# A change to a kernel

A Trainium2 kernel in raw Bass. Each change is traced through the code before it is run; then its result is given, and at the end why.

## The inputs

From the reference program:

~~~python
D_MODEL = 1024
BATCH = 1
SEQ = 128
DEPTH = 2
DEC_BATCH = 1
DEC_SEQ = 512
PAST_LEN = 128
GRID_W = 64
MIX_W = D_MODEL
N_HEADS = 4
QK_DIM = 64
V_DIM = 2 * QK_DIM
ATTN_W = N_HEADS * V_DIM
F_GROUPS = 4
F_CH = (MIX_W - ATTN_W) // F_GROUPS
FOURIER_W = F_GROUPS * F_CH
QK_W = N_HEADS * 2 * QK_DIM
IN_W = 2 * QK_W + ATTN_W + FOURIER_W
ROPE_THETA = 10000.0
Q_BLOCK = 128
D_FF = 2816
N_EXPERTS = 8
TOP_K = 2
D_FF_E = 1024
N_DENSE = (DEPTH + 1) // 2
N_MOE = DEPTH // 2
N_MOD = 6
EPS = 1e-6
kernel_name = "hybrid_diffattn_fnet_prefix_dit_step"
_drawn_inputs = setup_inputs
def setup_inputs(seed: int = 0) -> dict:
    key = jax.random.key(seed)
    ks = jax.random.split(key, 24)
    D = D_MODEL
    def nrm(k, shape, s):
        return jax.random.normal(k, shape, jnp.float32) * s
    return {
        "x_prompt": nrm(ks[0], (BATCH, SEQ, D), 1.0),
        "x_sample": nrm(ks[1], (DEC_BATCH, DEC_SEQ, D), 1.0),
        "cache_k": nrm(ks[2], (DEC_BATCH, DEPTH, PAST_LEN, N_HEADS, 2, QK_DIM), 1.0),
        "cache_v": nrm(ks[3], (DEC_BATCH, DEPTH, PAST_LEN, N_HEADS, V_DIM), 1.0),
        "c": nrm(ks[4], (DEC_BATCH, D), 1.0),
        "c_ctx": nrm(ks[5], (D,), 1.0),
        "g_attn_pre": 1.0 + nrm(ks[6], (DEPTH, D), 0.05),
        "g_attn_post": 1.0 + nrm(ks[7], (DEPTH, D), 0.05),
        "g_ffn_pre": 1.0 + nrm(ks[8], (DEPTH, D), 0.05),
        "g_ffn_post": 1.0 + nrm(ks[9], (DEPTH, D), 0.05),
        "w_ada": nrm(ks[10], (DEPTH, D, N_MOD * D), 0.5 * D ** -0.5),
        "b_ada": nrm(ks[11], (DEPTH, N_MOD * D), 0.01),
        "w_in": nrm(ks[12], (DEPTH, D, IN_W), D ** -0.5),
        "lam_params": nrm(ks[13], (DEPTH, 4, QK_DIM), 0.1),
        "g_subln": 1.0 + nrm(ks[14], (DEPTH, V_DIM), 0.05),
        "w_fnet": nrm(ks[15], (DEPTH, F_GROUPS, F_CH, F_CH), F_CH ** -0.5),
        "w_out": nrm(ks[16], (DEPTH, MIX_W, D), MIX_W ** -0.5),
        "w_gate": nrm(ks[17], (N_DENSE, D, D_FF), D ** -0.5),
        "w_up": nrm(ks[18], (N_DENSE, D, D_FF), D ** -0.5),
        "w_down": nrm(ks[19], (N_DENSE, D_FF, D), D_FF ** -0.5),
        "w_router": nrm(ks[20], (N_MOE, D, N_EXPERTS), D ** -0.5),
        "e_gate": nrm(ks[21], (N_MOE, N_EXPERTS, D, D_FF_E), D ** -0.5),
        "e_up": nrm(ks[22], (N_MOE, N_EXPERTS, D, D_FF_E), D ** -0.5),
        "e_down": nrm(ks[23], (N_MOE, N_EXPERTS, D_FF_E, D), D_FF_E ** -0.5),
    }
def setup_inputs(seed=0):
    import zlib
    import numpy as np
    out = dict(_drawn_inputs(seed))
    spreads = {}
    factors = {}
    for name, (base, spread) in spreads.items():
        noise = np.random.default_rng([zlib.crc32(name.encode()), seed]).standard_normal(out[name].shape)
        drawn = base * np.exp(spread * noise) if base else spread * noise
        out[name] = __import__('jax').numpy.asarray(drawn.astype(out[name].dtype))
    for name, factor in factors.items():
        out[name] = (out[name] * factor).astype(out[name].dtype)
    return out
~~~

## The kernel

This version passes the check below. Parts that the changes do not touch are left out, as marked.

~~~python
import math
from contextlib import ExitStack
import numpy as np
import concourse.bass as bass
from concourse import mybir
from concourse.alu_op_type import AluOpType as ALU
F32 = mybir.dt.float32
F32R = mybir.dt.float32r
U32 = mybir.dt.uint32
I32 = mybir.dt.int32
ACT = mybir.ActivationFunctionType
AX = mybir.AxisListType
D = 1024
KC = D // 128
L = 2
T_LAT, T_CTX, PAST = 512, 128, 128
T = T_LAT + T_CTX
NT = T // 128
# ... lines 19 to 22 left out
RING = 3
FIRST = 8
# ... lines 25 to 37 left out
ADA_STEPS = ((1, 1, 1, 1, 2), (1, 1, 1, 1, 0))
SH_A, SC_A, GT_A, SH_F, SC_F, GT_F = range(6)
V_BADA, V_GAPRE, V_GAPOST, V_GFPRE, V_GFPOST, V_C, V_CTX, V_SUB = 0, 48, 56, 64, 72, 80, 88, 96
def plan_units():
    units = [("ada", 0, u) for u in range(FIRST)]
# ... lines 43 to 57 left out
def stat_no(l, kind, t=0):
    if kind == "pre_a" and l == 0:
# ... lines 60 to 62 left out
    base = {"post_a": 6 + 21 * l, "pre_f": 6 + 21 * l, "post_f": 16 + 21 * l, "pre_a": 16}[kind]
# ... lines 64 to 68 left out
def stat_col(l, kind, t=0):
    return l * 40 + {"pre_a": 0, "sub": 20, "post_a": 5, "pre_f": 10, "post_f": 15}[kind] + t
# ... lines 71 to 85 left out
        before, k = self.total[b], self.per.get(b, 0) if self.i is not None else 0
# ... lines 87 to 89 left out
def build(nc, dram, out):
# ... lines 91 to 93 left out
    with ExitStack() as ctx:
# ... lines 95 to 104 left out
        x = sb("x", [128, NT, D])
# ... lines 106 to 108 left out
        y_h = at("y_h", [128, 2, D], F32R, x_off + 6144)
# ... lines 110 to 115 left out
        junk = at("junk", [128, NT, D], F32, act_off)
        o_all = at("o_all", [128, NT, H * V], F32, act_off + half_kc)
        probs = at("probs", [128, 2, 2, T], F32, act_off + 3 * half_kc)
        o_sq = at("o_sq", [128, NT, H * V], F32, act_off + 3 * half_kc)
        eacc = at("eacc", [128, NT, D], F32, act_off)
        xg = at("xg", [128, KC, 2, SLOTS], F32R, act_off + 20480)
        y_l = [at("y_l0", [128, D], F32R, act_off + 36864), at("y_l1", [128, D], F32R, x_off + 14336)]
# ... lines 123 to 132 left out
        aT = at("aT", [128, 2, T], F32, m_off + 45056)
# ... lines 134 to 140 left out
        acc = at("acc", [128, NT, D], F32, m_off + 25600)
        z = at("z", [128, NT, D], F32, m_off + 25600)
        ht_h = at("ht_h", [128, NT, D], F32R, m_off)
        ht_l = at("ht_l", [128, NT, D], F32R, m_off + 20480)
        junk2 = at("junk2", [128, NT, D], F32, m_off)
# ... lines 146 to 148 left out
        gate_bc = sb("gate_bc", [128, 2, D])
# ... lines 150 to 154 left out
        ident, rot, c128, s128 = (consts[:, 128 * i:128 * (i + 1)] for i in range(4))
# ... lines 156 to 163 left out
        vcol = sb("vcol", [128, L, 128])
        modc = sb("modc", [128, L, 48, 2])
        mulc = sb("mulc", [128, 2 * L, KC, 2])
# ... lines 167 to 213 left out
        x_wait = nc.dram_tensor("x_wait", (128, NT, D), F32, kind="Internal").ap()
        assert top[0] <= nc.sbuf_usable_end, top[0]
        ps = ctx.enter_context(nc.psum_tensor("ps", [128, 8 * BANK], F32))
        def bank(b, lo, hi):
            return ps[:, b * BANK + lo:b * BANK + hi]
# ... lines 219 to 224 left out
        bank_full = [sem(f"bank_full{b}") for b in range(8)]
        bank_free = [sem(f"bank_free{b}") for b in range(8)]
        params_landed, x_landed = sem("params_landed"), sem("x_landed")
# ... lines 228 to 232 left out
        arow_ready, mod_ready, mul_ready = sem("arow_ready"), sem("mod_ready"), sem("mul_ready")
        ssq_ready, rstd_ready = sem("ssq_ready"), sem("rstd_ready")
        z_ready = sem("z_ready")
        nrm_v_ready, nrm_h_ready, hn_ready = sem("nrm_v_ready"), sem("nrm_h_ready"), sem("hn_ready")
        q_out, k_out, f_out, v_out = sem("q_out"), sem("k_out"), sem("f_out"), sem("v_out")
        rope_ready = sem("rope_ready")
        nmax_ready, exp_ready, a_ready, aT_ready = sem("nmax_ready"), sem("exp_ready"), sem("a_ready"), sem("aT_ready")
# ... lines 240 to 256 left out
        dve_step = sem("dve_step")
# ... lines 258 to 261 left out
        def low_made(eng, n):
            if n < FIRST and n % 2 == 0:
# ... lines 264 to 267 left out
        def _(pe):
            mm = nc.tensor.matmul
            def fill(key, b):
                before = fills.next(key, b)
                if not (isinstance(before, int) and before == 0):
                    pe.wait_ge(bank_free[b], before)
# ... lines 274 to 286 left out
            def ada(n, b=7):
# ... lines 288 to 290 left out
                fill(("ada_row", l, u), b)
# ... lines 292 to 295 left out
                last.then_inc(bank_full[b], 1)
            def ada_turn(n, b=7):
                _, l, u = units[n]
                pe.wait_ge(arow_ready, l * 24 + u + 1)
                fill(("ada_col", l, u), b)
# ... lines 301 to 303 left out
                last.then_inc(bank_full[b], 1)
            def turn_norm(l, kind, product):
# ... lines 306 to 308 left out
                def turn(c):
                    b = 4 + 2 * (c % 2)
                    fill(("turn", m, c), b)
                    for t in range(NT):
                        last = nc.tensor.transpose(bank(b, t * 128, (t + 1) * 128), z[:, t, c * 128:(c + 1) * 128], ident)
                    last.then_inc(bank_full[b], 1)
# ... lines 315 to 323 left out
            def first_products(n, keys):
                def product(k):
                    if k == 0:
                        pe.wait_ge(wl_ready, n + 1)
                        fill(keys[0], 0)
                        fill(keys[1], 2)
                    for j, b in ((0, 0), (1, 2)):
# ... lines 331 to 333 left out
                        if k == KC - 1:
                            last.then_inc(bank_full[b], 1)
                return product
            def router_products(k):
                if k == 0:
                    fill(("router",), 0)
# ... lines 340 to 343 left out
                if k == KC - 1:
                    last.then_inc(bank_full[0], 1)
            def proj_in(l):
                for u in range(1, 6):
                    n = unit_no["in", l, u]
                    pe.wait_ge(wl_ready, n + 1)
                    for j in range(2):
                        c = 2 * u + j
                        b = 2 * (c % 4)
                        fill(("in", l, c), b)
                        three([bank(b, 0, HALF), bank(b + 1, 0, HALF)],
                              lambda w, k, j=j: w[:, k * COLS + j * 128:k * COLS + j * 128 + 128],
                              [(0, HALF), (HALF, T)], n % RING, range(KC)).then_inc(bank_full[b], 1)
                all_read()
                for c in range(2 * H):
                    pe.wait_ge(q_out if c % 2 == 0 else k_out, H * l + c // 2 + 1)
                    fill(("rot", l, c), c)
                    mm(bank(c, 0, T_LAT), rot, (qT if c % 2 == 0 else kT)[:, c // 2, 0:T_LAT],
                       start=True, stop=True).then_inc(bank_full[c], 1)
                for u in range(6, 8):
                    n = unit_no["in", l, u]
                    pe.wait_ge(wl_ready, n + 1)
                    for t in range(NT):
                        b = (5 * (u - 6) + t) % 8
                        fill(("val", l, u - 6, t), b)
                        for k in range(KC):
                            for i, (xp, w) in enumerate(((hn_h, wh), (hn_h, wl), (hn_l, wh))):
                                last = mm(bank(b, 0, COLS), xp[:, k, t * 128:(t + 1) * 128],
                                          w[n % RING][:, k * COLS:(k + 1) * COLS],
                                          start=(k == 0 and i == 0), stop=(k == KC - 1 and i == 2))
                        last.then_inc(bank_full[b], 1)
                all_read()
            def attention(l):
                n = unit_no["in", l, 7] + 1
                pe.wait_ge(v_out, 2 * NT * (l + 1))
# ... lines 379 to 394 stand in the diff
                                  start=(i == 0), stop=(i == len(tiles) - 1))
                    last.then_inc(bank_full[6], 1)
                for s, (h, t) in enumerate(steps):
                    pe.wait_ge(rope_ready, 2 * H * l + 2 * h + 2)
                    fill(("score", l, s), 0)
                    for m in range(2):
                        q = qT[64 * m:64 * m + 64, h, t * 128:(t + 1) * 128]
                        if t < 4:
                            for j in range(2):
                                last = mm(bank(2 * m + j, 0, HALF), q, kT[64 * m:64 * m + 64, h, j * HALF:(j + 1) * HALF],
                                          start=True, stop=True)
                        else:
                            last = mm(bank(2 * m, 0, T_CTX), q, kT[64 * m:64 * m + 64, h, T:T + T_CTX],
                                      start=True, stop=True)
                    last.then_inc(bank_full[0], 1)
                    if turn is not None:
# ... lines 411 to 425 stand in the diff
            def fourier(l):
                for i, m in enumerate((c128, s128)):
                    fill(("m12", l, i), i)
                    mm(bank(i, 0, 512), m, w_fn[:, :], start=True, stop=True).then_inc(bank_full[i], 1)
                pe.wait_ge(m12_ready, 2 * (l + 1))
                for t in range(NT):
                    for g2 in range(2):
                        b = 2 + (2 * t + g2) % 6
                        fill(("z", l, t, g2), b)
                        for g in (2 * g2, 2 * g2 + 1):
                            last = mm(bank(b, 256 * (g % 2), 256 * (g % 2) + 256), fT[:, g, t * 128:(t + 1) * 128],
                                      m12[:, g, :, :].rearrange("p a e -> p (a e)"), start=True, stop=True)
                        last.then_inc(bank_full[b], 1)
                all_read()
                pe.wait_ge(o_ready, 20 * (l + 1) + l + 1)
                for h in range(H):
                    b = 2 * h
                    fill(("sub", l, h), b)
                    for t in range(NT):
                        last = nc.tensor.transpose(bank(b, t * 128, (t + 1) * 128), o_all[:, t, h * V:(h + 1) * V], ident)
                    last.then_inc(bank_full[b], 1)
# ... lines 447 to 449 left out
                for i, name in enumerate(("cos", "sin")):
                    n = unit_no[name, l, 0]
                    pe.wait_ge(wl_ready, n + 1)
                    for g in range(G):
                        if i == 0:
                            fill(("mf", l, g), g)
# ... lines 456 to 461 left out
                        if i == 1:
                            last.then_inc(bank_full[g], 1)
                        elif g == G - 1:
                            last.then_inc(sums_used, 1)
                fill(("mfc", l), 4)
# ... lines 467 to 471 left out
                last.then_inc(bank_full[4], 1)
                all_read()
            def gate_rows(g):
                pe.wait_ge(gcol_ready, g + 1)
                for cond in range(2):
                    for hf in range(2):
                        b = 4 + 2 * cond + hf
                        fill(("gate_bc", g, cond, hf), b)
                        for c in range(4):
                            last = mm(bank(b, c * 128, (c + 1) * 128), gcol[:, 4 * hf + c, cond:cond + 1].broadcast_to([128, 128]),
                                      ident, start=True, stop=True)
                        last.then_inc(bank_full[b], 1)
            def proj_out(l):
                pe.wait_ge(mf_ready, 2 * G * (l + 1))
                pe.wait_ge(mxa_ready, H * (l + 1))
                for hf in range(2):
                    for kh in range(2):
                        n = unit_no["out", l, 2 * hf + kh]
                        pe.wait_ge(wl_ready, n + 1)
                        for t in range(NT):
                            b = (5 * hf + t) % 8
                            if kh == 0:
                                fill(("mix", l, hf, t), b)
# ... lines 495 to 500 left out
                            if kh == 1:
                                last.then_inc(bank_full[b], 1)
                            elif t == NT - 1:
                                last.then_inc(sums_used, 1)
            def hidden(l, key, n0, i, slots, k):
                for part, name in enumerate(("gate", "up")):
# ... lines 507 to 509 left out
                    for j in range(2):
                        b = 2 * j
                        fill((key, name, j), b)
                        three([bank(b, 0, HALF), bank(b + 1, 0, HALF)],
                              lambda w, kk, j=j: w[:, kk * COLS + j * 128:kk * COLS + j * 128 + 128],
                              [(0, HALF), (HALF, T)], slots[part], range(KC)).then_inc(bank_full[b], 1)
            def down(l, key, n, i, slot, k):
                pe.wait_ge(wl_ready, n + 1 + i * k)
                pe.wait_ge(hid_ready, 2 + (i * 2 if k else 2 * (N_BLK - 1)))
                for t in range(NT):
                    for hf in range(2):
                        r = 2 * t + hf
                        b = 4 + r % 4
                        fill((key, "down", r), b)
                        for f in range(2):
                            for j, (xp, w) in enumerate(((hid_h, wh), (hid_h, wl), (hid_l, wh))):
                                last = mm(bank(b, 0, 512), xp[:, f, t * 128:(t + 1) * 128],
                                          w[slot][:, f * D + hf * 512:f * D + hf * 512 + 512],
                                          start=(f == 0 and j == 0), stop=(f == 1 and j == 2))
                        last.then_inc(bank_full[b], 1)
# ... lines 530 to 541 left out
            def gather(key, chunks):
                for c in chunks:
                    b = c % 4
                    fill((key, "xg", c), b)
# ... lines 546 to 549 left out
                    last.then_inc(bank_full[b], 1)
            def experts():
                def turn_back(t):
                    for i, src in enumerate((hn_h, hn_l)):
                        b = 2 + 2 * ((2 * t + i) % 3)
                        fill(("ht", i, t), b)
                        for c in range(KC):
                            last = nc.tensor.transpose(bank(b, c * 128, (c + 1) * 128),
                                                       src[:, c, t * 128:(t + 1) * 128].bitcast(F32), ident)
                        last.then_inc(bank_full[b], 1)
                pe.wait_ge(lgT_ready, 1)
                fill(("logits",), 0)
                for t in range(NT):
                    last = nc.tensor.transpose(bank(0, t * E, (t + 1) * E), lgT[0:E, t * 128:(t + 1) * 128], ident[0:E, 0:E])
                last.then_inc(bank_full[0], 1)
# ... lines 565 to 569 left out
                fill(("pos",), 0)
                mm(bank(0, 0, NT * E), tri, sel[:, :, :].rearrange("p t e -> p (t e)"), start=True, stop=False)
                mm(bank(0, 0, NT * E), ones[:, :], csel[:, :, :].rearrange("p t e -> p (t e)"), start=False, stop=True)
                mm(bank(0, NT * E, (NT + 1) * E), ones[:, :], tsel[:, :], start=True, stop=True).then_inc(bank_full[0], 1)
# ... lines 574 to 576 left out
                def turn(i, tiles):
                    pe.wait_ge(xg_act, 4 + i * 4)
                    pe.wait_ge(xg_dve, 4 + i * 4)
                    for j, (kind, q) in enumerate(EXP_UNITS):
                        w_h, w_l = wh[(N_STATIC + j) % RING], wl[(N_STATIC + j) % RING]
                        pe.wait_ge(wl_ready, N_STATIC + j + 1 + i * N_EU)
                        if kind != "down":
                            b = 2 * (q % 2) + (kind == "up")
                            fill(("exp", kind, q), b)
# ... lines 586 to 591 left out
                            last.then_inc(bank_full[b], 1)
                        else:
                            pe.wait_ge(ehid_ready, q + 1 + i * EXP_BLK)
                            for st in range(tiles):
                                for hf in range(2):
                                    b = 4 + 2 * st + hf
                                    if q == 0:
                                        fill(("y", st, hf), b)
                                    for f in range(2):
                                        for p, (xp, w) in enumerate(((ehid_h, w_h), (ehid_h, w_l), (ehid_l, w_h))):
                                            last = mm(bank(b, 0, 512), xp[:, f, st * 128:(st + 1) * 128],
                                                      w[:, f * D + hf * 512:f * D + hf * 512 + 512],
                                                      start=(q == 0 and f == 0 and p == 0),
                                                      stop=(q == EXP_BLK - 1 and f == 1 and p == 2), skip_group_check=True)
                                    if q == EXP_BLK - 1:
                                        last.then_inc(bank_full[b], 1)
                            if q < EXP_BLK - 1:
                                last.then_inc(sums_used, 1)
                            elif tiles == 1:
                                for hf in range(2):
                                    fill(("y", 1, hf), 6 + hf)
                                    pe.nop().then_inc(bank_full[6 + hf], 1)
                        if j == 1:
                            for st, b in ((0, 2), (1, 3)):
                                fill(("pickT", st), b)
                                for t in range(4):
                                    last = nc.tensor.transpose(bank(b, t * 128, (t + 1) * 128),
                                                               pick[:, t, st * 128:(st + 1) * 128].bitcast(F32), ident)
                                last.then_inc(bank_full[b], 1)
                            fill(("pickT", 2), 4)
                            for st in range(2):
                                last = nc.tensor.transpose(bank(4, st * 128, (st + 1) * 128),
                                                           pick[:, 4, st * 128:(st + 1) * 128].bitcast(F32), ident)
                            last.then_inc(bank_full[4], 1)
                            fill(("gslot",), 5)
# ... lines 627 to 630 left out
                            last.then_inc(bank_full[5], 1)
# ... lines 632 to 637 left out
                    for r in range(2 * NT):
                        t, hf = divmod(r, 2)
                        fill(("scatter", r), r % 4)
                        for st in range(tiles):
                            for p, yy in enumerate((y_h[:, st, :], y_l[st][:, :])):
                                last = mm(bank(r % 4, 0, 512), pickT[:, st, t * 128:(t + 1) * 128],
                                          yy[:, hf * 512:(hf + 1) * 512],
                                          start=(st == 0 and p == 0), stop=(st == tiles - 1 and p == 1))
                        last.then_inc(bank_full[r % 4], 1)
# ... lines 647 to 660 left out
            fill(("lam",), 0)
            pe.wait_ge(lam_v, 1)
            mm(bank(0, 0, 2 * L), ones[0:64, :], lam2[:, :, :].rearrange("p l a -> p (l a)"),
               start=True, stop=True).then_inc(bank_full[0], 1)
            pe.wait_ge(cond_ready, 1)
            pe.wait_ge(dft_ready, 1)
            for u in range(FIRST):
# ... lines 668 to 670 left out
            ada_turn(FIRST - 1, 5)
            for l in range(L):
                turn_norm(l, "pre_a", first_products(unit_no["in", l, 0], [("in", l, 0), ("in", l, 1)]))
# ... lines 674 to 680 left out
        def full(eng, key, i=0, back=0):
            b, first, k = fills.named[key]
            first -= back * k
            eng.wait_ge(bank_full[b], first + i * k if k else first)
# ... lines 685 to 704 left out
        def _(sp):
            sp.dma_start(consts[:, :], dram["consts"]).then_inc(params_landed, 16)
            sp.dma_start(vcol[:, :, :], dram["vcol"]).then_inc(params_landed, 16)
            sp.dma_start(lamt[:, :, :], dram["lam"]).then_inc(params_landed, 16)
            sp.dma_start(w_rt[:, :, :], dram["w_router"]).then_inc(params_landed, 16)
            sp.dma_start(w_fn[:, :], dram["w_fnet"][0]).then_inc(params_landed, 16)
            def unit(n, i=0, k=0, slot=None):
                s = n % RING
                if k:
                    sp.wait_ge(wl_ready, n - RING + 1 + i * k)
                elif n >= RING:
                    low_made(sp, n - RING)
                src = dram["stream"][n] if not k else dram["stream"][bass.ds(n + i * k, 1)].rearrange("a p n -> p (a n)")
                sp.dma_start(raw[s][:, :], src).then_inc(raw_landed[s], 16)
            def expert(e, turn):
                for j in range(N_EU):
                    m = N_STATIC + j
# ... lines 722 to 728 stand in the diff
            for l in range(L):
                first = unit_no["in", l, 0]
                while n < first + RING + 1:
                    unit(n)
                    n += 1
                multiplied(sp, first)
                sp.dma_start(kT[:, :, T_LAT:T], dram["cache_k"][l]).then_inc(cache_landed, 16)
                sp.dma_start(vt[:, NT, :], dram["cache_v"][l]).then_inc(cache_landed, 16)
                ready = unit_no["in", l, 7] + 1
                while n < ready + RING:
                    unit(n)
                    n += 1
                sp.wait_ge(k_out, H * (l + 1))
                sp.wait_ge(v_out, 2 * NT * (l + 1))
                sp.dma_start(out["new_k"][l], kT[:, :, T:T + T_CTX]).then_inc(stored, 16)
# ... lines 744 to 750 left out
                while n < body:
# ... lines 752 to 759 left out
                while n <= last:
                    unit(n)
                    n += 1
            while n < N_STATIC:
# ... lines 764 to 778 left out
        def _(pool):
# ... lines 780 to 782 left out
            steps = [0]
# ... lines 784 to 787 left out
            def rsqrt(l, kind, width, no, count=1):
                c = stat_col(l, kind, no)
                pool.wait_ge(ssq_ready, stat_no(l, kind, no))
                nc.gpsimd.tensor_scalar(msq[:, c:c + count], ssq[:, c:c + count], 1.0 / width, EPS, ALU.mult, ALU.add).then_inc(pool_step, 1)
                steps[0] += 1
                pool.wait_ge(pool_step, steps[0])
                nc.gpsimd.tensor_tensor(rstd[:, c:c + count], msq[:, c:c + count], mhalf[:, 0:count], ALU.pow).then_inc(rstd_ready, 1)
            def two_norms(first, second):
                for t in range(NT + 1):
                    if t < NT:
                        rsqrt(*first, D, t)
                    if t:
                        rsqrt(*second, D, t - 1)
            n = 0
            def upto(n1):
                nonlocal n
                while n < n1:
                    split(n)
                    n += 1
            for l in range(L):
# ... lines 808 to 817 stand in the diff
                two_norms((l, "post_a"), (l, "pre_f"))
                if l == 0:
                    upto(unit_no["gate", l, 0] + 2)
                    full(pool, ("turn", 1, KC - 1))
                    nc.gpsimd.memset(acc[:, :, :], 0.0).then_inc(acc_zero, 1)
                if l == 0:
                    last = unit_no["down", l, N_BLK - 1]
                    trips = (last + 1 - n) // RING
                    with pool.Fori(0, trips) as i:
                        for j in range(RING):
                            split(n + j, i, RING)
                    n += trips * RING
                    upto(last + 2)
                else:
                    for j in range(RING):
                        split(n + j)
# ... lines 834 to 842 left out
                if l + 1 < L:
                    two_norms((l, "post_f"), (l + 1, "pre_a"))
                else:
                    for t in range(NT):
                        rsqrt(l, "post_f", D, t)
        @block.scalar
        def _(act):
# ... lines 850 to 852 left out
                act.wait_ge(raw_landed[s], 16 * (n // RING + 1) + i * (16 * (k // RING)))
                if not k and n >= RING:
                    multiplied(act, n - RING)
                nc.scalar.copy(wh[s][:, :], raw[s][:, :]).then_inc(wh_ready, 1)
            def square(l, kind, src, t, to):
                c = stat_col(l, kind, t)
                nc.scalar.activation(to[:, t, :], src[:, t, :], ACT.Square, accum_out=ssq[:, c:c + 1]).then_inc(ssq_ready, 1)
            def two_norms(first, second, to):
                r = 2 * first[0] + (first[1] == "post_f")
                for t in range(NT + 1):
                    if t < NT:
                        act.wait_ge(y_ready, NT * r + t + 1)
                        square(*first, acc, t, to)
                    if t:
                        act.wait_ge(x_ready, NT * r + t)
                        square(*second, x, t - 1, to)
# ... lines 869 to 874 stand in the diff
                    if c >= 2:
                        act.wait_ge(hn_ready, KC * m + c - 1)
                    for cond, (lo, hi) in enumerate(((0, T_LAT), (T_LAT, T))):
                        nc.scalar.activation(nrm_v[:, c % 2, lo:hi], ps[:, b * BANK + lo:b * BANK + hi], ACT.Identity,
                                             bias=modc[:, l, sh * KC + c, cond:cond + 1], scale=mulc[:, m, c, cond:cond + 1]).then_inc(nrm_v_ready, 1)
                    act.wait_ge(nrm_v_ready, 2 * (KC * m + c + 1))
                    nc.scalar.copy(hn_h[:, c, :], nrm_v[:, c % 2, :]).then_inc(nrm_h_ready, 1)
                    act.nop().then_inc(bank_free[b], 1)
            n = 0
            def ahead(stage):
                nonlocal n
                while n < min(stage + RING, N_STATIC):
                    split(n)
                    n += 1
            act.wait_ge(params_landed, 80)
            cs = cond_s[:, :, :]
            vc = vcol[:, 0, V_C:V_C + 16].rearrange("p (a c) -> p c a", a=2)
            nc.scalar.activation(cs, vc, ACT.Silu).then_inc(cond_act, 1)
            act.wait_ge(cond_act, 1)
            nc.scalar.copy(cond_p[:, :, 0:2], cs).then_inc(cond_act, 1)
            nc.scalar.copy(dft_h[:, :], consts[:, 256:512]).then_inc(act_const, 1)
            nc.scalar.copy(rt_h[:, :, :], w_rt[:, :, :]).then_inc(act_const, 1)
            full(act, ("lam",))
# ... lines 898 to 904 stand in the diff
            for l in range(L):
                n_in = unit_no["in", l, 0]
                norm_high(l, "pre_a")
                for u in range(6):
                    ahead(n_in + u)
                    for j in range(2):
                        c = 2 * u + j
                        if c < 4:
                            full(act, ("in", l, c))
                            nc.scalar.copy(qT[:, c, :].rearrange("p (a n) -> p a n", a=2), pair(2 * (c % 4))).then_inc(q_out, 1)
                            act.wait_ge(q_out, H * l + c + 1)
                            act.nop().then_inc(bank_free[2 * (c % 4)], 1)
                        if c >= 8:
                            full(act, ("in", l, c))
                            nc.scalar.copy(fT[:, c - 8, :].rearrange("p (a n) -> p a n", a=2), pair(2 * (c % 4))).then_inc(f_out, 1)
# ... lines 920 to 924 left out
                def turned(s):
                    full(act, ("aT", l, s))
                    w = T if s % NT < 4 else 128
                    nc.scalar.copy(aT[:, s % 2, 0:w], bank(4, 0, w)).then_inc(aT_ready, 1)
                    act.wait_ge(aT_ready, 20 * l + s + 1)
                    act.nop().then_inc(bank_free[4], 1)
                for s in range(H * NT):
# ... lines 932 to 935 left out
                    for m in range(2):
                        src = pair(2 * m) if t < 4 else bank(2 * m, 0, T_CTX)
                        dst = probs[:, s % 2, m, 0:T].rearrange("p (a n) -> p a n", a=2) if t < 4 else probs[:, s % 2, m, 0:T_CTX]
                        if s >= 2 and m == 0:
                            full(act, ("aT", l, s - 2))
# ... lines 941 to 944 left out
                    for _ in range(ADA_STEPS[l][t]):
# ... lines 946 to 1003 left out
                two_norms((l, "post_f"), (l + 1, "pre_a"), junk)
# ... lines 1005 to 1012 left out
            for t in range(NT):
                for i, ht in enumerate((ht_h, ht_l)):
                    full(act, ("ht", i, t))
                    b = fills.named["ht", i, t][0]
                    nc.scalar.copy(ht[:, t, :], ps[:, b * BANK:b * BANK + D]).then_inc(ht_ready, 1)
# ... lines 1018 to 1074 left out
        def _(dve):
            v = nc.vector
            chain = [0]
            def link(ins):
                chain[0] += 1
                ins.then_inc(dve_step, 1)
                dve.wait_ge(dve_step, chain[0])
            def ada_row(l, u):
                full(dve, ("ada_row", l, u))
                b = fills.named["ada_row", l, u][0]
                v.tensor_copy(arow[:, :], ps[0:4, b * BANK:b * BANK + COLS]).then_inc(arow_ready, 1)
                dve.wait_ge(arow_ready, 24 * l + u + 1)
                dve.nop().then_inc(bank_free[b], 1)
            def ada_col(l, u):
                full(dve, ("ada_col", l, u))
                b = fills.named["ada_col", l, u][0]
                v.tensor_tensor(modc[:, l, 2 * u:2 * u + 2, :], bank(b, 0, 4).rearrange("p (j a) -> p j a", j=2),
                                vcol[:, l, V_BADA + 2 * u:V_BADA + 2 * u + 2].unsqueeze(2).broadcast_to([128, 2, 2]),
                                ALU.add).then_inc(mod_ready, 1)
                dve.wait_ge(mod_ready, 24 * l + u + 1)
                dve.nop().then_inc(bank_free[b], 1)
            def modulation(l, kind):
# ... lines 1097 to 1104 stand in the diff
                v.tensor_scalar(z[:, t, :], x[:, t, :], rstd[:, c:c + 1], None, ALU.mult).then_inc(z_ready, 1)
            def norm_low(l, kind):
                m = 2 * l + (kind == "pre_f")
                for c in range(KC):
                    dve.wait_ge(nrm_h_ready, KC * m + c + 1)
                    v.tensor_tensor(hn_l[:, c, :], nrm_v[:, c % 2, :], hn_h[:, c, :].bitcast(F32), ALU.subtract).then_inc(hn_ready, 1)
            def tail(first, second, produce):
                r = 2 * first[0] + (first[1] == "post_f")
                for t in range(NT + 2):
                    if t < NT:
                        produce(t)
                    if 1 <= t <= NT:
                        residual(*first, t - 1)
                    if t >= 2:
                        normalise(*second, t - 2)
            def attention(l):
                col = None
                todo = [(0, u) for u in range(8, 24)] + [(1, u) for u in range(8)] if l == 0 else [(1, u) for u in range(8, 24)]
                def drain_o(s):
                    h, t = divmod(s, NT)
                    full(dve, ("o", l, s))
                    v.tensor_copy(o_all[:, t, h * V:(h + 1) * V], bank(6, 0, V)).then_inc(o_ready, 1)
                    dve.wait_ge(o_ready, 21 * l + s + 1)
                    dve.nop().then_inc(bank_free[6], 1)
                for s in range(H * NT):
                    t = s % NT
                    w = T if t < 4 else T_CTX
                    full(dve, ("score", l, s))
                    if t < 4:
                        src = ps[:, 0:4 * BANK].rearrange("p (m a n) -> p m a n", m=2, a=2)[:, :, :, 0:HALF]
                        link(v.tensor_reduce(smx[:, :], src, AX.XY, ALU.max))
                    else:
                        src = ps[:, 0:4 * BANK].rearrange("p (m n) -> p m n", m=2)[:, :, 0:T_CTX]
                        link(v.tensor_reduce(smx[:, :], src, AX.X, ALU.max))
                    v.tensor_scalar(nmx[:, :], smx[:, :], -SCALE, None, ALU.mult).then_inc(nmax_ready, 1)
# ... lines 1140 to 1147 stand in the diff
                    p0, p1 = probs[:, s % 2, 0, 0:w], probs[:, s % 2, 1, 0:w]
                    link(v.tensor_scalar(p0, p0, rsum[:, 0:1], None, ALU.mult))
                    v.scalar_tensor_tensor(out=p0, in0=p1, scalar=rneg[:, 0:1], in1=p0, op0=ALU.mult, op1=ALU.add).then_inc(a_ready, 1)
                    for a in range(ADA_STEPS[l][t]):
                        if a:
# ... lines 1153 to 1158 stand in the diff
                drain_o(H * NT - 1)
            def fourier(l):
                for i in range(2):
                    if i == 0 and l == 1:
                        dve.wait_ge(params_landed, 96)
                    full(dve, ("m12", l, i))
                    v.tensor_scalar(m12[:, :, i, :], bank(i, 0, 512).rearrange("p (g e) -> p g e", g=G),
                                    1.0 if i == 0 else -1.0, None, ALU.mult).then_inc(m12_ready, 1)
                    dve.wait_ge(m12_ready, 2 * l + i + 1)
                    dve.nop().then_inc(bank_free[i], 1)
                gate_column(2 * l)
                link(v.tensor_tensor(o_sq[:, :, :], o_all[:, :, :], o_all[:, :, :], ALU.mult))
                c = stat_col(l, "sub")
                v.tensor_reduce(ssq[:, c:c + 20], o_sq[:, :, :].rearrange("p t (h e) -> p (t h) e", h=H), AX.X, ALU.add).then_inc(ssq_ready, 1)
                dve.wait_ge(ssq_ready, stat_no(l, "sub"))
# ... lines 1174 to 1183 left out
                v.tensor_tensor(o3, o3, rstd[:, c:c + 20].unsqueeze(2).broadcast_to([128, 20, V]), ALU.mult).then_inc(o_ready, 1)
# ... lines 1185 to 1187 left out
                for h in range(H):
# ... lines 1189 to 1191 left out
                    v.tensor_scalar(sub_v[:, h % 2, :], bank(2 * h, 0, T), gsub[:, l:l + 1], None, ALU.mult).then_inc(sub_v_ready, 1)
# ... lines 1193 to 1209 left out
            def gate_column(g):
                l, f = divmod(g, 2)
                vec, gain = ((GT_A, V_GAPOST), (GT_F, V_GFPOST))[f]
                v.tensor_tensor(gcol[:, :, :], modc[:, l, vec * KC:(vec + 1) * KC, :],
                                vcol[:, l, gain:gain + KC].unsqueeze(2).broadcast_to([128, KC, 2]), ALU.mult).then_inc(gcol_ready, 1)
# ... lines 1215 to 1222 left out
            def residual(l, kind, t):
# ... lines 1224 to 1227 left out
                link(v.scalar_tensor_tensor(out=y[:, t, :], in0=y[:, t, :], scalar=rstd[:, c:c + 1],
                                            in1=gate_bc[:, 0 if t < 4 else 1, :], op0=ALU.mult, op1=ALU.mult))
                v.tensor_tensor(x[:, t, :], x[:, t, :], y[:, t, :], ALU.add).then_inc(x_ready, 1)
            def products(l, key, i, k):
                for j in range(2):
                    full(dve, (key, "up", j), i)
                    view = sg[:, j, :].rearrange("p (a n) -> p a n", a=2)
                    v.tensor_tensor(view, view, pair(2 * j), ALU.mult).then_inc(hv_ready, 1)
# ... lines 1236 to 1248 left out
            def route():
# ... lines 1250 to 1261 left out
                io = iota8.unsqueeze(1).broadcast_to([128, NT, E])
                link(v.tensor_tensor(sel[:, :, :], io, idxf[:, :, 0:1].broadcast_to([128, NT, E]), ALU.is_equal))
                link(v.tensor_tensor(gsel[:, :, :], io, idxf[:, :, 1:2].broadcast_to([128, NT, E]), ALU.is_equal))
# ... lines 1265 to 1267 left out
                link(v.tensor_tensor(g12[:, :, 1], g12[:, :, 0], gexp[:, :], ALU.mult))
                link(v.tensor_tensor(gates[:, :, :], sel[:, :, :], g12[:, :, 0:1].broadcast_to([128, NT, E]), ALU.mult))
                link(v.tensor_tensor(pos[:, :, :], gsel[:, :, :], g12[:, :, 1:2].broadcast_to([128, NT, E]), ALU.mult))
# ... lines 1271 to 1281 left out
                link(v.tensor_tensor(pos[:, :, :], pos[:, :, :], sel[:, :, :], ALU.mult))
# ... lines 1283 to 1292 left out
                link(v.tensor_scalar(trips_f[:, 0:1], trips_f[:, 1:2], float(E), None, ALU.mult))
# ... lines 1294 to 1312 left out
            def experts():
# ... lines 1314 to 1318 left out
                with dve.Fori(0, trips) as i:
                    for q in range(EXP_BLK):
# ... lines 1321 to 1323 left out
                        v.tensor_tensor(sg2, sg2, bank(2 * (q % 2) + 1, 0, 2 * SLOTS), ALU.mult).then_inc(ehv_ready, 1)
# ... lines 1325 to 1350 left out
                    for st in range(2):
                        for hf in range(2):
# ... lines 1353 to 1355 left out
                            v.scalar_tensor_tensor(out=y_l[st][:, hf * 512:(hf + 1) * 512], in0=bank(b, 0, 512), scalar=gslot[:, st:st + 1],
                                                   in1=y_h[:, st, hf * 512:(hf + 1) * 512].bitcast(F32), op0=ALU.mult, op1=ALU.subtract).then_inc(yl_ready, 1)
# ... lines 1358 to 1369 left out
            lt = lamt[:, :, :].rearrange("p l (a b) -> p l a b", a=2)
            v.tensor_tensor(lam2[:, :, :], lt[:, :, :, 0], lt[:, :, :, 1], ALU.mult).then_inc(lam_v, 1)
            dve.wait_ge(cond_act, 2)
            v.tensor_tensor(cond_p[:, :, 2:4], cond_s[:, :, :], cond_p[:, :, 0:2].bitcast(F32), ALU.subtract).then_inc(cond_ready, 1)
            dve.wait_ge(act_const, 2)
            v.tensor_tensor(dft_l[:, :], consts[:, 256:512], dft_h[:, :].bitcast(F32), ALU.subtract).then_inc(dft_ready, 1)
            v.tensor_tensor(rt_l[:, :, :], w_rt[:, :, :], rt_h[:, :, :].bitcast(F32), ALU.subtract).then_inc(dft_ready, 1)
            dve.wait_ge(bank_free[0], 1)
            link(v.tensor_tensor(nlam[:, :], lame[:, :, 1], lame[:, :, 0], ALU.subtract))
            for l in range(L):
                lam_init = 0.8 - 0.6 * math.exp(-0.3 * l)
                link(v.tensor_scalar(nlam[:, l:l + 1], nlam[:, l:l + 1], -lam_init, None, ALU.add))
                link(v.tensor_scalar(gsub[:, l:l + 1], vcol[:, l, V_SUB:V_SUB + 1], 1.0 - lam_init, None, ALU.mult))
            def low_first(n):
                dve.wait_ge(wh_ready, n + 1)
                v.tensor_tensor(wl[n % RING][:, :], raw[n % RING][:, :], wh[n % RING][:, :].bitcast(F32), ALU.subtract).then_inc(wl_first, 1)
# ... lines 1386 to 1399 stand in the diff
                    b = 2 * (c % 4)
                    full(dve, ("in", l, c))
                    v.tensor_copy(kT[:, c - 4, 0:HALF], bank(b, 0, HALF)).then_inc(dve_step, 1)
                    v.tensor_copy(kT[:, c - 4, HALF:T_LAT], bank(b + 1, 0, T_LAT - HALF)).then_inc(dve_step, 1)
                    chain[0] += 2
                    dve.wait_ge(dve_step, chain[0])
                    v.tensor_copy(kT[:, c - 4, T:T + T_CTX], bank(b + 1, T_LAT - HALF, HALF)).then_inc(k_out, 1)
                    dve.wait_ge(k_out, H * l + c - 3)
                    dve.nop().then_inc(bank_free[b], 1)
                for c in range(2 * H):
                    full(dve, ("rot", l, c))
                    a = (qT if c % 2 == 0 else kT)[:, c // 2, 0:T_LAT]
                    link(v.tensor_tensor(rope_t[:, :], bank(c, 0, T_LAT), sin_r, ALU.mult))
                    dve.nop().then_inc(bank_free[c], 1)
                    link(v.tensor_tensor(a, a, cos_r, ALU.mult))
                    v.tensor_tensor(a, a, rope_t[:, :], ALU.add).then_inc(rope_ready, 1)
# ... lines 1416 to 1457 left out
                modulation(l + 1, "pre_a")
# ... lines 1459 to 1464 left out
                tail((l, "post_f"), (l + 1, "pre_a"), summed)
# ... lines 1466 to 1495 left out
def kernel(x_prompt, x_sample, cache_k, cache_v, c, c_ctx, g_attn_pre, g_attn_post, g_ffn_pre, g_ffn_post,
# ... lines 1497 to 1534 left out
    arrays = {
        "stream": stream,
        "consts": consts,
        "vcol": vrows.transpose(2, 0, 1),
        "x": x_all.reshape(NT, 128, D).transpose(1, 0, 2),
# ... lines 1540 to 1548 left out
    shapes = {"y": (128, NT, D), "new_k": (L, 128, H, T_CTX), "new_v": (L, 128, H * V)}
# ... lines 1550 to 1552 left out
    y = A(r["y"]).transpose(1, 0, 2).reshape(T, D)
# ... lines 1554 to 1557 left out
~~~

## The check

Each version is built for the chip and then run in the instruction-level simulator with its race detector on. The run must end, and the outputs must be finite and agree with the reference within bounds. A version can fail by a data race, a semaphore race, a deadlock, NaN or inf, wrong values, a read of memory that it has not written, or a refusal by the build. The simulator fills memory that was never written with NaN and refuses most reads of bytes that still belong to an earlier tile.

## Change 1, to the kernel above

~~~diff
--- before.py
+++ after.py
@@ -379,16 +379,18 @@
                 pe.wait_ge(cache_landed, 32 * (l + 1))
                 steps = [(h, t) for h in range(H) for t in range(NT)]
                 turn = None
+                def turn_probs(s):
+                    no = 20 * l + s
+                    tiles = 5 if s % NT < 4 else 1
+                    pe.wait_ge(a_ready, no + 1)
+                    fill(("aT", l, s), 4)
+                    for i in range(tiles):
+                        last = nc.tensor.transpose(bank(4, i * 128, (i + 1) * 128), probs[:, s % 2, 0, i * 128:(i + 1) * 128], ident)
+                    last.then_inc(bank_full[4], 1)
                 def values(s):
                     h, t = steps[s]
-                    no = 20 * l + s
                     tiles = [0, 1, 2, 3, 5] if t < 4 else [4]
-                    pe.wait_ge(a_ready, no + 1)
-                    fill(("aT", l, s), 4)
-                    for i in range(len(tiles)):
-                        last = nc.tensor.transpose(bank(4, i * 128, (i + 1) * 128), probs[:, s % 2, 0, i * 128:(i + 1) * 128], ident)
-                    last.then_inc(bank_full[4], 1)
-                    pe.wait_ge(aT_ready, no + 1)
+                    pe.wait_ge(aT_ready, 20 * l + s + 1)
                     fill(("o", l, s), 6)
                     for i, kt in enumerate(tiles):
                         last = mm(bank(6, 0, V), aT[:, s % 2, i * 128:(i + 1) * 128], vt[:, kt, h * V:(h + 1) * V],
@@ -411,15 +413,20 @@
                         ada_turn(turn)
                         turn = None
                     if s:
-                        values(s - 1)
+                        turn_probs(s - 1)
                     for a in range(ADA_STEPS[l][t]):
                         if a:
                             ada_turn(n - 1)
                         ada(n)
                         turn = n
                         n += 1
+                        if s and a == 0:
+                            values(s - 1)
+                    if s and ADA_STEPS[l][t] == 0:
+                        values(s - 1)
                 if turn is not None:
                     ada_turn(turn)
+                turn_probs(len(steps) - 1)
                 values(len(steps) - 1)
                 assert n == unit_no["cos", l, 0], (l, n, unit_no["cos", l, 0])
                 all_read()
@@ -722,7 +729,7 @@
                     sp.wait_ge(wl_ready, m - RING + 1 + turn * N_EU)
                     sp.dma_start(raw[m % RING][:, :], dram["stream"][bass.ds(m + e * N_EU, 1)].rearrange("a p n -> p (a n)")).then_inc(raw_landed[m % RING], 16)
             n = 0
-            while n < RING:
+            while n < 2 * RING:
                 unit(n)
                 n += 1
             sp.dma_start(x[:, :, :], dram["x"]).then_inc(x_landed, 16)
@@ -808,10 +815,9 @@
                 if l == 0:
                     for n in range(1, FIRST, 2):
                         split(n, count=2)
-                        if n == 3:
-                            for t in range(NT):
-                                rsqrt(0, "pre_a", D, t)
                     n = FIRST
+                    for t in range(NT):
+                        rsqrt(0, "pre_a", D, t)
                 upto(unit_no["cos", l, 0] + 2)
                 rsqrt(l, "sub", V, 0, 20)
                 upto(min(unit_no["gate", l, 0] + 1, N_STATIC))
@@ -869,6 +875,7 @@
             def norm_high(l, kind):
                 m = 2 * l + (kind == "pre_f")
                 sh = SH_A if kind == "pre_a" else SH_F
+                act.wait_ge(mul_ready, m + 1)
                 for c in range(KC):
                     b = fills.named["turn", m, c][0]
                     full(act, ("turn", m, c))
@@ -898,7 +905,7 @@
             free(nc.scalar.activation(lame[:, :, :].rearrange("p l a -> p (l a)"), bank(0, 0, 2 * L), ACT.Exp), ("lam",))
             for u in range(FIRST):
                 ahead(u)
-                if u == 1:
+                if u == 5:
                     act.wait_ge(x_landed, 16)
                     for t in range(NT):
                         square(0, "pre_a", x, t, junk)
@@ -1097,8 +1104,8 @@
                 m = 2 * l + (kind == "pre_f")
                 sc, vg = (SC_A, V_GAPRE) if kind == "pre_a" else (SC_F, V_GFPRE)
                 link(v.tensor_scalar(mulc[:, m, :, :], modc[:, l, sc * KC:(sc + 1) * KC, :], 1.0, None, ALU.add))
-                link(v.tensor_tensor(mulc[:, m, :, :], mulc[:, m, :, :],
-                                     vcol[:, l, vg:vg + KC].unsqueeze(2).broadcast_to([128, KC, 2]), ALU.mult))
+                v.tensor_tensor(mulc[:, m, :, :], mulc[:, m, :, :],
+                                vcol[:, l, vg:vg + KC].unsqueeze(2).broadcast_to([128, KC, 2]), ALU.mult).then_inc(mul_ready, 1)
             def normalise(l, kind, t):
                 dve.wait_ge(rstd_ready, stat_no(l, kind, t))
                 c = stat_col(l, kind, t)
@@ -1140,8 +1147,6 @@
                     if col:
                         ada_col(*col)
                         col = None
-                    if s:
-                        drain_o(s - 1)
                     dve.wait_ge(exp_ready, 40 * l + 2 * s + 2)
                     link(v.reciprocal(rsum[:, :], ssum[:, :]))
                     link(v.tensor_scalar(rneg[:, :], rsum[:, 1:2], nlam[:, l:l + 1], None, ALU.mult))
@@ -1153,6 +1158,10 @@
                             ada_col(*col)
                         col = todo.pop(0)
                         ada_row(*col)
+                        if s and a == 0:
+                            drain_o(s - 1)
+                    if s and ADA_STEPS[l][t] == 0:
+                        drain_o(s - 1)
                 assert not todo
                 if col:
                     ada_col(*col)
@@ -1386,14 +1395,15 @@
             low_first(0)
             low_first(2)
             for u in range(FIRST):
+                if u == FIRST - 1:
+                    dve.wait_ge(x_landed, 16)
+                    for t in range(NT):
+                        normalise(0, "pre_a", t)
                 ada_row(0, u)
                 if u % 2 and u + 3 < FIRST:
                     low_first(u + 3)
                 ada_col(0, u)
             modulation(0, "pre_a")
-            dve.wait_ge(x_landed, 16)
-            for t in range(NT):
-                normalise(0, "pre_a", t)
             for l in range(L):
                 norm_low(l, "pre_a")
                 for c in range(4, 8):
~~~

### Trace

1. The diff in order.
 - PE attention: `values` splits into `turn_probs` (aT transposes, banks 4 and 5) and `values` (bank 6), with `ada` (bank 7) between.
 - SP: six units load before `x`.
 - Pool: the five `rsqrt(0, "pre_a", D, t)` move behind all first splits.
 - ACT: `norm_high` gains `act.wait_ge(mul_ready, m + 1)`, and the `x` squares move from u == 1 to u == 5.
 - DVE `modulation`: its second op increments `mul_ready` in place of `dve_step`.
 - DVE attention: `drain_o(s - 1)` moves behind the first `ada_row`.
 - DVE start: the five `normalise(0, "pre_a", t)` move ahead of `ada_row(0, 7)`.

2. PE attention, s = 0. `ADA_STEPS[0][0]` is 1, so one `ada` runs, with no turn_probs or values. At s = 1 the order is scores, ada_turn, turn_probs(0), ada, values(0). At s = 4, l = 0 there are two adas: ada, values(3), ada_turn, ada. At t = 4, l = 1 there are none, and the separate `if` calls values. After s = 19, turn_probs(19) and values(19) run. Each s gets exactly one of each.

3. Can aT slot s % 2 be overwritten early? `turned(s)` waits for the aT fill of s, whose transposes stand behind values(s - 1), and so behind values(s - 2), on PE. The PSUM and TensorE pages of the Trainium skill say matmuls start and complete in program order, so the last reader of the slot has finished. The aT fill itself needs bank 4 freed by the previous `turned`, which frees it after waiting on its own copy.

4. Does the new order on DVE cycle with PE? At s, DVE needs the scores of s, then `ada_col` of the pending unit. PE issues that turn right after the scores, and its row was copied during s - 1. DVE publishes a_ready, then takes the row of the new unit. PE issues that row before values(s - 1). `drain_o(s - 1)` then meets values(s - 1), which needs aT_ready for s - 1 from ACT, fed by turn_probs(s - 1) and already possible. For a = 1, DVE does ada_col and then ada_row, while PE does ada_turn and then ada. The orders match. The `o_ready` waits keep 21 * l + s + 1 with the same sequence of increments. The probs slots are still guarded by `full(act, ("aT", l, s - 2))`. The position of `turned` in the ACT loop is left out, but its input never depends on DVE's later drain.

5. Do SP's first six units jam before `x`? Units 3, 4 and 5 wait for the low parts of 0, 1 and 2. Low 0 and low 2 come from DVE's `low_first(0)` and `low_first(2)`. Low 1 comes from Pool's split(1). None of these needs `x`. So `x` is issued after unit 5.

6. ACT at u = 5 runs `ahead(5)`, which splits unit 7. This needs raw 7, hence low 4 (DVE `low_first(4)` at u = 1), and multiplied(4) on PE. PE reaches ada(4) with rows up to 2 and columns up to 1 served by DVE, so nothing waits on the squares. Pool's split(7) needs `wh` of 7 and stands ahead of its rsqrts. DVE ends u = 6 once PE has ada_turn(6). Even if that comes behind ada(7), low 7 does not need rstd. Then rstd arrives and the five normalises run. There is no cycle.

7. `mul_ready`: modulation runs once per m, in the order of norms, so m + 1 is the matching count. The first op is still linked. The `modc` columns were completed through the `mod_ready` waits before it, so the bias read is covered too. For m = 0, ACT could otherwise reach `mulc` early, because z_ready no longer follows modulation. The new wait closes that. The chain count drops along with the removed link, so `dve_step` stays consistent.

8. What else did the old position of normalise order? Previously `z_ready` was incremented after `ada_col(0, 7)` had waited on `mod_ready`. PE's wait for z therefore also meant that DVE had read the last column. Now z_ready reaches 5 before ada_col(0, 7). PE issues `ada_turn(FIRST - 1, 5)`, which writes bank 5. DVE reads it as `bank(b, 0, 4)` and frees it by `bank_free[5]`.

9. PE's next work is `turn_norm(0, "pre_a", ...)`. For c = 0, b = 4 and `fill(("turn", m, c), b)` can wait on `bank_free[4]` only. Its loop covers t = 0 to 4. With t = 4 the target is `bank(4, 512, 640)`. A bank is 512 fp32, so those are columns 0 to 127 of bank 5, the very columns 0 to 3 that ada_col(0, 7) reads.

10. Is there a wait for bank 5 between them? After the change the five z increments are older than the column read, and PE waits for `arow_ready` of 8 before ada_turn. That says the row was copied, not the column. The mul_ready wait is on ACT and holds back ACT's read of banks 4 and 5, not PE's write. The printed lines between `ada_turn(FIRST - 1, 5)` and `turn_norm` contain no `all_read()`. Three lines at the head of turn_norm are left out, and a drain of all banks there would order the two. What the printed code gives is a missing edge: PE writes bank 5 while DVE may still read it. The PSUM page states that a TensorE write and a VectorE read in one bank and quadrant at once is a collision. A late read would also give wrong `modc` columns 14 and 15.

11. Banks 6 and 7 for c = 1: a row of unit 7 in a bank is read before `arow_ready`, which PE waits for, so that read is ordered. The early write of `z` falls in the m region, which no printed early step uses. x is only read.

12. Weighing: the attention reorder, the six loads, the rsqrt move and mul_ready all close. The remaining fault is bank 5, between `ada_col(0, 7)` and the fifth transpose of turn c = 0. The bank 4 fill does not cover it, and z_ready lost that order. Nothing else fails earlier. The forecast is a data race in PSUM, with the unseen head of turn_norm as the remaining doubt.

Verdict before the run: it fails with a data race (chance of passing: 27 in 100).

### Result

The version passed the check.

## Why change 1 passed

A near version failed with a data race:

~~~text
RaceCondition: Single-core race (core 0)
READ(mulc_104) without proper synchronization with prior op WRITE(mulc_104) which is DVE instruction #36, but this READ is only synchronized with DVE instructions through #34.
Prior Instruction I-9948 : DVE TensorTensor wait:S[dve_step]>=6 out=[dt.float32@mulc_104_set:[[64, 128], [1, 16]]] in=[dt.float32@mulc_104_set:[[64, 128], [1, 16]], dt.float32@vcol_102_set+48:[[256, 128], [1, 8], [0, 2]]] op=AluOpType.mult  update:S[dve_step]++1
[cut]
~~~

From that version to this one:

~~~diff
--- before.py
+++ after.py
@@ -876,4 +876,5 @@
                 m = 2 * l + (kind == "pre_f")
                 sh = SH_A if kind == "pre_a" else SH_F
+                act.wait_ge(mul_ready, m + 1)
                 for c in range(KC):
                     b = fills.named["turn", m, c][0]
@@ -1104,6 +1105,6 @@
                 sc, vg = (SC_A, V_GAPRE) if kind == "pre_a" else (SC_F, V_GFPRE)
                 link(v.tensor_scalar(mulc[:, m, :, :], modc[:, l, sc * KC:(sc + 1) * KC, :], 1.0, None, ALU.add))
-                link(v.tensor_tensor(mulc[:, m, :, :], mulc[:, m, :, :],
-                                     vcol[:, l, vg:vg + KC].unsqueeze(2).broadcast_to([128, KC, 2]), ALU.mult))
+                v.tensor_tensor(mulc[:, m, :, :], mulc[:, m, :, :],
+                                vcol[:, l, vg:vg + KC].unsqueeze(2).broadcast_to([128, KC, 2]), ALU.mult).then_inc(mul_ready, 1)
             def normalise(l, kind, t):
                 dve.wait_ge(rstd_ready, stat_no(l, kind, t))
~~~

The easiest place to break is the first norm's read of `mulc`. Before the change, the first `normalise(0, "pre_a", t)` calls followed `modulation(0, "pre_a")`. Its last op was inside `link(...)`, which waits on `dve_step`, so `z_ready`, then PE's turn, then ACT's `full(act, ("turn", m, c))` implied a finished `mulc`. With normalise moved ahead of unit 7's row, that chain no longer carries `mulc`.

The near version shows the result. Its writer waits for `dve_step` at 6: one link for `nlam`, four in the two-layer loop, and the first op of `modulation`. It is therefore the second, multiplying op, DVE #36. The read was ordered only through #34. The message does not name the reader; it is likely ACT's `scale=mulc[:, m, c, cond:cond + 1]`.

The two differing places close it: the multiply now does `.then_inc(mul_ready, 1)` on its own completion, and `norm_high` waits `act.wait_ge(mul_ready, m + 1)`. One increment per norm in m order makes the count exact. The rule comes from the message and the code: a cross-engine read needs a wait that covers the last write.

Bank 5 is another place that could break. The run reported no race there, but the ordering line is not printed.

On a chip. No chip run of this version is shown, and a pass in the simulator leaves that open.

The trace in hindsight. Step 10 went wrong. It says "What the printed code gives is a missing edge" while also noting that the head of `turn_norm` is not printed; an unresolved question was ranked as a fault. The printed code shows that `fill` waits for one bank's count and that wide uses of banks are often set apart by `all_read()`, as before the rotations in `proj_in`. That should have kept bank 5 open, not made it the forecast. The code shown could not settle it, and the passing run reported no race there.

Step 8 is right that `z_ready` no longer follows the unit 7 column read, but that alone removes no order that another wait may hold. Step 12 carried the error into the forecast.

Step 7 found the real risk and closed it with the right line and count. Steps 2 to 4 hold on recount.

To carry over. When a producer's step is moved ahead of another write on its engine, list every buffer that its semaphore used to cover for readers on other engines, and check that each is still covered by a wait. Where the order may lie in unprinted lines, keep it as a doubt, not a finding.
